# Keeping TensorE busy around the first feed-forward phase: filler matmuls, and a new order for the layer-0 output-projection weights and modulation columns

A Trainium2 kernel in Tile, reviewed for correctness before it was run.

## The reference

~~~python
import jax, jax.numpy as jnp
from jax import lax
import numpy as np
D_MODEL = 1024
BATCH = 1
SEQ = 256
DEPTH = 2
N_EVEN = (DEPTH + 1) // 2
N_ODD = DEPTH // 2
EPS = 1e-6
CHUNK = 128
A_WIDTH = D_MODEL // 2
A_GROUPS = 4
A_HD = A_WIDTH // A_GROUPS
B_WIDTH = D_MODEL // 2
POOL_WINDOWS = (2, 4, 8, 16)
B_GROUPS = len(POOL_WINDOWS)
B_HD = B_WIDTH // B_GROUPS
E_IN = 2 * A_WIDTH + B_WIDTH
E_OUT = A_WIDTH + B_WIDTH
C_WIDTH = D_MODEL // 2
CONV_W = 3
MLA_HEADS = 4
Q_LORA = 256
KV_LORA = 256
QK_NOPE = 128
QK_ROPE = 64
QK_HD = QK_NOPE + QK_ROPE
V_HD = 128
ROPE_THETA = 10000.0
Q_BLOCK = 128
O_IN = 3 * C_WIDTH + Q_LORA + KV_LORA + QK_ROPE
O_OUT = C_WIDTH + MLA_HEADS * V_HD
D_FF = 2816
N_EXPERTS = 8
TOP_K = 2
D_FF_EXPERT = 3584
kernel_name = "hybrid_gmlp_pool_conv_mla_moe_adaln"
def rmsnorm(x, w):
    xf = x.astype(jnp.float32)
    y = xf * lax.rsqrt(jnp.mean(xf * xf, axis=-1, keepdims=True) + EPS)
    return (y * w.astype(jnp.float32)).astype(x.dtype)
def layernorm(x, w, b):
    xf = x.astype(jnp.float32)
    mu = jnp.mean(xf, axis=-1, keepdims=True)
    var = jnp.mean(jnp.square(xf - mu), axis=-1, keepdims=True)
    y = (xf - mu) * lax.rsqrt(var + EPS)
    return (y * w.astype(jnp.float32) + b.astype(jnp.float32)).astype(x.dtype)
def swiglu(h, w_gu, w_down):
    g, u = jnp.split(h @ w_gu, 2, axis=-1)
    return (jax.nn.silu(g) * u) @ w_down
def mixer_a(uv, ln_w, ln_b, w_s, b_s):
    bsz, s, _ = uv.shape
    u, v = jnp.split(jax.nn.gelu(uv), 2, axis=-1)
    v = layernorm(v, ln_w, ln_b)
    v = v.reshape(bsz, s // CHUNK, CHUNK, A_GROUPS, A_HD)
    w = w_s * jnp.tril(jnp.ones((CHUNK, CHUNK), dtype=w_s.dtype))[None]
    sv = jnp.einsum('gts,bnsgd->bntgd', w, v) + b_s.T[None, None, :, :, None]
    return u * sv.reshape(bsz, s, A_WIDTH)
def mixer_b(p, w_grp, scale):
    bsz, s, _ = p.shape
    cs = jnp.pad(jnp.cumsum(p.astype(jnp.float32), axis=1), ((0, 0), (1, 0), (0, 0)))
    t = jnp.arange(s)
    pooled = []
    for gi, win in enumerate(POOL_WINDOWS):
        csg = cs[..., gi * B_HD:(gi + 1) * B_HD]
        hi = csg[:, 1:]
        lo = jnp.pad(csg, ((0, 0), (win - 1, 0), (0, 0)))[:, :s]
        count = jnp.minimum(t + 1, win).astype(jnp.float32)[None, :, None]
        pooled.append((hi - lo) / count)
    pooled = jnp.concatenate(pooled, axis=-1).astype(p.dtype) - p
    y = jnp.einsum('bsgd,gde->bsge', pooled.reshape(bsz, s, B_GROUPS, B_HD), w_grp)
    return y.reshape(bsz, s, B_WIDTH) * scale
def mixer_c(bch, conv_w):
    s = bch.shape[1]
    bg, cg, h = jnp.split(bch, 3, axis=-1)
    z = jnp.pad(cg * h, ((0, 0), (CONV_W - 1, 0), (0, 0)))
    conv = sum(conv_w[k] * z[:, k:k + s] for k in range(CONV_W))
    return bg * conv
def rope(x, positions):
    inv_freq = ROPE_THETA ** (-jnp.arange(0, QK_ROPE, 2, dtype=jnp.float32) / QK_ROPE)
    ang = positions.astype(jnp.float32)[..., None] * inv_freq
    cos = jnp.cos(ang)[:, :, None, :].astype(x.dtype)
    sin = jnp.sin(ang)[:, :, None, :].astype(x.dtype)
    x1, x2 = jnp.split(x, 2, axis=-1)
    return jnp.concatenate([x1 * cos - x2 * sin, x2 * cos + x1 * sin], axis=-1)
def mixer_d(cq, ckv, kpe, positions, q_a_norm, w_uq, kv_norm, w_ukv, q_norm_w, k_norm_w):
    bsz, s, _ = cq.shape
    q = (rmsnorm(cq, q_a_norm) @ w_uq).reshape(bsz, s, MLA_HEADS, QK_HD)
    kv = (rmsnorm(ckv, kv_norm) @ w_ukv).reshape(bsz, s, MLA_HEADS, QK_NOPE + V_HD)
    k_nope, v = kv[..., :QK_NOPE], kv[..., QK_NOPE:]
    k_pe = jnp.broadcast_to(kpe[:, :, None, :], (bsz, s, MLA_HEADS, QK_ROPE))
    k = jnp.concatenate([k_nope, k_pe], axis=-1)
    q = rmsnorm(q, q_norm_w)
    k = rmsnorm(k, k_norm_w)
    q = jnp.concatenate([q[..., :QK_NOPE], rope(q[..., QK_NOPE:], positions)], axis=-1)
    k = jnp.concatenate([k[..., :QK_NOPE], rope(k[..., QK_NOPE:], positions)], axis=-1)
    nb = s // Q_BLOCK
    qb = q.reshape(bsz, nb, Q_BLOCK, MLA_HEADS, QK_HD).transpose(1, 0, 2, 3, 4)
    key_pos = jnp.arange(s)
    sm_scale = QK_HD ** -0.5
    def block(args):
        qi, bi = args
        sc = jnp.einsum('bqhd,bkhd->bhqk', qi, k, preferred_element_type=jnp.float32) * sm_scale
        qpos = bi * Q_BLOCK + jnp.arange(Q_BLOCK)
        sc = jnp.where(key_pos[None, :] <= qpos[:, None], sc, -1e30)
        pr = jax.nn.softmax(sc, axis=-1).astype(v.dtype)
        return jnp.einsum('bhqk,bkhd->bqhd', pr, v)
    o = lax.map(block, (qb, jnp.arange(nb)))
    return o.transpose(1, 0, 2, 3, 4).reshape(bsz, s, MLA_HEADS * V_HD)
def moe_swiglu(h, router_w, w_gu, w_down):
    logits = (h @ router_w).astype(jnp.float32)
    top_v, top_i = lax.top_k(logits, TOP_K)
    wts = jax.nn.softmax(top_v, axis=-1)
    gates = jnp.einsum('bsk,bske->bse', wts, jax.nn.one_hot(top_i, N_EXPERTS, dtype=jnp.float32)).astype(h.dtype)
    y = jnp.zeros_like(h)
    for e in range(N_EXPERTS):
        y = y + gates[..., e:e + 1] * swiglu(h, w_gu[e], w_down[e])
    return y
def setup_inputs(seed: int = 0) -> dict:
    key = jax.random.key(seed)
    keys = jax.random.split(key, 40)
    ctr = [0]
    def nrm(shape, scale):
        k = keys[ctr[0]]
        ctr[0] += 1
        return jax.random.normal(k, shape, jnp.float32) * scale
    def gain(shape):
        return 1.0 + nrm(shape, 0.1)
    D = D_MODEL
    return {
        "x": nrm((BATCH, SEQ, D), 1.0),
        "c": nrm((BATCH, D), 1.0),
        "positions": jnp.broadcast_to(jnp.arange(SEQ, dtype=jnp.int32), (BATCH, SEQ)),
        "norm_mix_w": gain((DEPTH, D)),
        "norm_ffn_w": gain((DEPTH, D)),
        "ada_w": nrm((DEPTH, D, 6 * D), D ** -0.5),
        "ada_b": nrm((DEPTH, 6 * D), 0.02),
        "e_w_in": nrm((N_EVEN, D, E_IN), D ** -0.5),
        "a_ln_w": gain((N_EVEN, A_WIDTH)),
        "a_ln_b": nrm((N_EVEN, A_WIDTH), 0.02),
        "a_w_s": nrm((N_EVEN, A_GROUPS, CHUNK, CHUNK), CHUNK ** -0.5),
        "a_b_s": gain((N_EVEN, A_GROUPS, CHUNK)),
        "b_w_grp": nrm((N_EVEN, B_GROUPS, B_HD, B_HD), B_HD ** -0.5),
        "b_scale": gain((N_EVEN, B_WIDTH)),
        "e_w_out": nrm((N_EVEN, E_OUT, D), E_OUT ** -0.5),
        "ffn_w_gu": nrm((N_EVEN, D, 2 * D_FF), D ** -0.5),
        "ffn_w_down": nrm((N_EVEN, D_FF, D), D_FF ** -0.5),
        "o_w_in": nrm((N_ODD, D, O_IN), D ** -0.5),
        "c_conv_w": nrm((N_ODD, CONV_W, C_WIDTH), CONV_W ** -0.5),
        "q_a_norm": gain((N_ODD, Q_LORA)),
        "w_uq": nrm((N_ODD, Q_LORA, MLA_HEADS * QK_HD), Q_LORA ** -0.5),
        "kv_norm": gain((N_ODD, KV_LORA)),
        "w_ukv": nrm((N_ODD, KV_LORA, MLA_HEADS * (QK_NOPE + V_HD)), KV_LORA ** -0.5),
        "q_norm_w": gain((N_ODD, QK_HD)),
        "k_norm_w": gain((N_ODD, QK_HD)),
        "o_w_out": nrm((N_ODD, O_OUT, D), O_OUT ** -0.5),
        "router_w": nrm((N_ODD, D, N_EXPERTS), D ** -0.5),
        "moe_w_gu": nrm((N_ODD, N_EXPERTS, D, 2 * D_FF_EXPERT), D ** -0.5),
        "moe_w_down": nrm((N_ODD, N_EXPERTS, D_FF_EXPERT, D), D_FF_EXPERT ** -0.5),
    }
def reference(x, c, positions, norm_mix_w, norm_ffn_w, ada_w, ada_b,
              e_w_in, a_ln_w, a_ln_b, a_w_s, a_b_s, b_w_grp, b_scale, e_w_out,
              ffn_w_gu, ffn_w_down,
              o_w_in, c_conv_w, q_a_norm, w_uq, kv_norm, w_ukv, q_norm_w, k_norm_w,
              o_w_out, router_w, moe_w_gu, moe_w_down):
    c_act = jax.nn.silu(c)
    for layer in range(DEPTH):
        mod = c_act @ ada_w[layer] + ada_b[layer]
        sh_m, sc_m, g_m, sh_f, sc_f, g_f = [m[:, None, :] for m in jnp.split(mod, 6, axis=-1)]
        h = rmsnorm(x, norm_mix_w[layer]) * (1 + sc_m) + sh_m
        if layer % 2 == 0:
            i = layer // 2
            p = h @ e_w_in[i]
            ya = mixer_a(p[..., :2 * A_WIDTH], a_ln_w[i], a_ln_b[i], a_w_s[i], a_b_s[i])
            yb = mixer_b(p[..., 2 * A_WIDTH:], b_w_grp[i], b_scale[i])
            mix = jnp.concatenate([ya, yb], axis=-1) @ e_w_out[i]
        else:
            i = layer // 2
            p = h @ o_w_in[i]
            o0 = 3 * C_WIDTH
            o1 = o0 + Q_LORA
            o2 = o1 + KV_LORA
            yc = mixer_c(p[..., :o0], c_conv_w[i])
            yd = mixer_d(p[..., o0:o1], p[..., o1:o2], p[..., o2:], positions,
                         q_a_norm[i], w_uq[i], kv_norm[i], w_ukv[i], q_norm_w[i], k_norm_w[i])
            mix = jnp.concatenate([yc, yd], axis=-1) @ o_w_out[i]
        x = x + g_m * mix
        h = rmsnorm(x, norm_ffn_w[layer]) * (1 + sc_f) + sh_f
        if layer % 2 == 0:
            ffn = swiglu(h, ffn_w_gu[layer // 2], ffn_w_down[layer // 2])
        else:
            i = layer // 2
            ffn = moe_swiglu(h, router_w[i], moe_w_gu[i], moe_w_down[i])
        x = x + g_f * ffn
    return x
_drawn_inputs = setup_inputs
def setup_inputs(seed=0):
    import zlib
    import numpy as np
    out = dict(_drawn_inputs(seed))
    spreads = {}
    factors = {'a_ln_b': 3.388, 'q_a_norm': 3.818, 'q_norm_w': 4.895, 'k_norm_w': 5.889}
    for name, (base, spread) in spreads.items():
        noise = np.random.default_rng([zlib.crc32(name.encode()), seed]).standard_normal(out[name].shape)
        drawn = base * np.exp(spread * noise) if base else spread * noise
        out[name] = __import__('jax').numpy.asarray(drawn.astype(out[name].dtype))
    for name, factor in factors.items():
        out[name] = (out[name] * factor).astype(out[name].dtype)
    return out
~~~

## The kernel before

This version passed the check below.

Parts that the change does not touch are left out, as marked.

~~~python
from contextlib import ExitStack
import concourse.bass as bass
import concourse.tile as tile
from concourse import mybir
from concourse._compat import with_exitstack
F32 = mybir.dt.float32
F32R = mybir.dt.float32r
BF16 = mybir.dt.bfloat16
I32 = mybir.dt.int32
U32 = mybir.dt.uint32
AF = mybir.ActivationFunctionType
OP = mybir.AluOpType
AX = mybir.AxisListType
PSUM = bass.MemoryType.PSUM
D = 1024
S = 256
KD = 8
DFF = 2816
NE = 8
EFF = 3584
EPS = 1e-6
CH = 2048
RING = 5
RING2, RING3 = 8, 3
EARLY = 13
HB, LB = 6, 5
NJ = DFF // 128
K_NM, K_NF, K_AB, K_BS, K_CV, K_QA, K_KV = 0, 16, 32, 128, 132, 144, 146
K_QW, K_KW = 148, 149
RANKS = (7, 0, 3, 1, 4, 2, 5, 6)
CAPS = (64, 128, 64, 128, 64, 128, 64, 64)
K_CT = 150
NCOLS = 158
R_LW, R_LB, R_BS, R_CNT, R_QP, R_IF = 0, 512, 1024, 1536, 2048, 2176
NROWS = 2208
@with_exitstack
def trunk_kernel(ctx, tc, x_in, c_in, pos_in, cols_in, rows_in,
# ... lines 38 to 41 left out
    per = ctx.enter_context(tc.tile_pool(name="per", bufs=1))
    ring = ctx.enter_context(tc.tile_pool(name="ring", bufs=1))
    hl = ctx.enter_context(tc.tile_pool(name="hl", bufs=3))
    psA = ctx.enter_context(tc.tile_pool(name="psA", bufs=4, space=PSUM))
    psB = ctx.enter_context(tc.tile_pool(name="psB", bufs=2, space=PSUM))
    psT = ctx.enter_context(tc.tile_pool(name="psT", bufs=2, space=PSUM))
    dense = ctx.enter_context(ExitStack())
    wide = dense.enter_context(tc.tile_pool(name="wide", bufs=1))
    acols = dense.enter_context(tc.tile_pool(name="acols", bufs=1))
    xnp = dense.enter_context(tc.tile_pool(name="xnp", bufs=2))
    adp = dense.enter_context(tc.tile_pool(name="adp", bufs=2))
    ll = dense.enter_context(tc.tile_pool(name="ll", bufs=LB))
    class Phase:
        def __init__(self, name, side="left", **bufs):
            self.cm, self.bufs = tc.tile_pool(name=name, bufs=1, side=side, reuse_waits="tile"), bufs
# ... lines 57 to 61 left out
        def tile(self, shape, dt, tag=None, name=None):
            return self.p.tile(shape, dt, tag=tag or name, name=name, bufs=self.bufs.get(tag, 2 if tag else 1))
# ... lines 64 to 68 left out
    def take(dt):
        at = free.pop(0)
        t = at[0].tile([128, CH], dt, tag=at[1], name=nm("raw"))
        place_of[id(t)] = at
        return t
    def leave(t):
        free.append(place_of.pop(id(t)))
    def load(src, f):
        t = take(F32)
        sp.dma_start(t[:, :f], src)
        return t
    class Halves:
        def __init__(self, tag, bufs, f):
            self.f, self.t, self.tag, self.bufs = f // 2, [], tag, bufs
        def to(self, q):
            assert q == len(self.t)
            self.t.append((hl if self.tag == "H" else ll).tile([128, CH // 2], F32R, tag=self.tag, name=nm(self.tag), bufs=self.bufs))
# ... lines 86 to 115 left out
    def psa(n="pa"):
        return psA.tile([128, 512], F32, tag="A", name=nm(n))
    def psb(n="pb"):
        return psB.tile([128, 512], F32, tag="B", name=nm(n))
    def pst(n="pt"):
        return psT.tile([128, 512], F32, tag="T", name=nm(n))
    def all_partitions(row):
        return row.rearrange("o n -> (o n)").partition_broadcast(128)
    cact = wide.tile([128, D], F32, tag="w4", name="cact")
    sp.dma_start(cact, all_partitions(c_in[:, :]))
    cols = wide.tile([128, NCOLS], F32, name="cols")
    sp.dma_start(cols, cols_in)
    xs = []
    for i in range(2):
        t = per.tile([128, D], F32, name=f"x{i}")
        sp.dma_start(t, x_in[i * 128:(i + 1) * 128, :])
        xs.append(t)
    ident = per.tile([128, 128], F32, name="ident")
    iota = per.tile([128, 128], F32, name="iota")
    ones = wide.tile([128, 128], F32, name="ones")
    cmask = wide.tile([128, 256], F32, name="cmask")
    qkrow = wide.tile([128, 160], F32, name="qkrow")
    pos = per.tile([128, 2], I32, name="pos")
    router = wide.tile([128, KD, NE], F32, name="router")
    upper = wide.tile([128, 128], F32, name="upper")
    invf = qkrow[:, 128:160]
    gp.iota(iota, pattern=[[1, 128]], base=0, channel_multiplier=0, allow_small_or_imprecise_dtypes=True)
    dist = wide.tile([128, 128], F32, name="dist")
# ... lines 144 to 149 left out
    nhalf = per.tile([128, 8], F32, name="nhalf")
    vec.memset(nhalf, -0.5)
    act.activation(cact, cact, AF.Silu)
    ccol = wide.tile([128, KD], F32, name="ccol")
    act.activation(ccol, cols[:, K_CT:K_CT + KD], AF.Silu)
    quart = wide.tile([128, 1], F32, name="quart")
    vec.tensor_reduce(quart, ident[:, 0:128:32], AX.X, OP.add)
    mods = per.tile([128, 2, 48], F32, name="mods")
    def scale_col(layer, part, wcol, q):
        a = acols.tile([128, 2], F32, tag="acol", name=nm("acol"), bufs=8)
# ... lines 160 to 164 left out
    def gate_copy(pool, rows):
        g = pool.tile([128, D], F32, tag="w4", name=nm("grow"))
# ... lines 167 to 169 left out
    def gate_row(layer, part, n, ps):
        for q in range(4):
            j = part * 8 + n * 4 + q
            pe.transpose(ps[:, q * 128:(q + 1) * 128], mods[:, layer, j:j + 1].to_broadcast([128, 128]), ident)
        return ps
    cosn = wide.tile([128, 2, 2, 32], F32, name="cosn")
    def rotary():
        posf = sm.tile([128, 2], F32, name="posf")
        vec.tensor_copy(posf, pos)
        MAGIC = 12582912.0
        P1, P2, P3 = 6.28125, 0.0019350051879882812, 3.0199157663446332e-07
        ang = sm.tile([128, 2, 32], F32, name="ang")
        vec.tensor_tensor(ang, invf[:, None, :].to_broadcast([128, 2, 32]), posf[:, :, None].to_broadcast([128, 2, 32]), OP.mult)
        kk = sm.tile([128, 2, 32], F32, name="kk")
        rr = sm.tile([128, 2, 2, 32], F32, name="rr")
# ... lines 185 to 196 left out
    def normed():
        ss = [sm.tile([128, 4], F32, tag="ss", name=nm("ss")) for _ in range(2)]
        xn = [xnp.tile([128, D], F32, tag="xn", name=nm("xn")) for _ in range(2)]
        for i in range(2):
            for n in range(2):
                sq = adp.tile([128, 512], BF16, tag="junk", name=nm("sq"))
# ... lines 203 to 208 left out
    class HT:
        def __init__(self, pool, xn, layer, ffn, split_it=True):
            self.pool, self.xn, self.layer, self.split = pool, xn, layer, split_it
            self.sc, self.sh = (4, 3) if ffn else (1, 0)
            self.ps, self.out = {}, {}
            self.w = (K_NF if ffn else K_NM) + layer * 8
            if split_it:
                self.H = pool.tile([128, KD, S], F32R, tag="w8", name=nm("hH"))
                self.L = pool.tile([128, KD, S], F32R, tag="w8", name=nm("hL"))
            else:
                self.full = pool.tile([128, KD, S], F32, tag="w8", name=nm("hF"))
# ... lines 220 to 228 left out
        def evac(self, q, on_act=False, ac=None):
            ac = ac or scale_col(self.layer, self.sc, self.w, q)
            ps = self.ps.pop(q)
            sl = slice(q * 2, q * 2 + 2)
            dst = self.pool.tile([128, 2, S], F32, tag="w2", name=nm("hf")) if self.split else self.full[:, sl, :]
            for kk in range(2):
                j = self.sh * 8 + q * 2 + kk
                src, sh = ps[:, kk * 256:(kk + 1) * 256], mods[:, self.layer, j:j + 1]
                if on_act:
                    act.activation(dst[:, kk, :], src, AF.Identity, bias=sh, scale=ac[:, kk:kk + 1])
                else:
                    vec.tensor_scalar(dst[:, kk, :], src, ac[:, kk:kk + 1], sh, op0=OP.mult, op1=OP.add)
            if self.split:
                act.copy(self.H[:, sl, :], dst)
            self.out[q] = dst
        def low(self, q, eng):
            sl = slice(q * 2, q * 2 + 2)
            eng.tensor_tensor(self.L[:, sl, :], self.out.pop(q), self.H[:, sl, :].bitcast(F32), OP.subtract)
    def mm3_b(outs, ks, xH, xL, wH, wL, first, last, by_tile=False):
        tiles = list(enumerate(outs))
# ... lines 249 to 272 left out
    class Close:
        def __init__(self, pool, outs, parts, g):
            self.pool, self.outs, self.parts, self.g = pool, outs, parts, g
            self.ss = [per.tile([128, 4], F32, tag="ss", name=nm("ss"), bufs=2) for _ in range(2)]
# ... lines 277 to 286 left out
        def add(self, i, n):
            sl = slice(n * 512, (n + 1) * 512)
            t = self.pool.tile([128, 512], F32, tag="w2", name=nm("res"))
            vec.tensor_tensor(t, self.outs[i][n], self.g[:, sl], OP.mult)
            vec.tensor_tensor(xs[i][:, sl], xs[i][:, sl], t, OP.add)
        def square(self, i, n):
            sq = adp.tile([128, 512], BF16, tag="junk", name=nm("sq"))
# ... lines 294 to 309 left out
    acolf = per.tile([128, KD], F32, name="acolf")
    aR = wide.tile([128, KD, NE], F32, name="aR")
    shR = per.tile([128, NE], F32, name="shR")
    strict = per.tile([128, 128], BF16, name="strict")
    onesb = per.tile([128, 128], BF16, name="onesb")
    def router_parts():
        vec.scalar_tensor_tensor(acolf, mods[:, 1, 32:40], 1.0, cols[:, K_NF + 8:K_NF + 16], OP.add, OP.mult)
        vec.tensor_tensor(aR, router, acolf[:, :, None].to_broadcast([128, KD, NE]), OP.mult)
        vec.tensor_tensor(strict, upper, ident, OP.subtract)
        vec.memset(onesb, 1.0)
        shr = sm.tile([128, KD, NE], F32, name="shr")
        vec.tensor_tensor(shr, router, mods[:, 1, 24:32, None].to_broadcast([128, KD, NE]), OP.mult)
        shs = sm.tile([128, NE], F32, name="shs")
        vec.tensor_reduce(shs, shr.rearrange("p k e -> p e k"), AX.X, OP.add)
# ... lines 324 to 326 left out
    class Route:
        def __init__(self, lgp, ss):
            self.lgp, self.ss = lgp, ss
            t = lambda n, w, dt=F32: per.tile([128, 2, w], dt, name=n)
            self.stat = per.tile([128, 8, NE], F32, name="stat")
# ... lines 332 to 349 left out
        def place(self, i):
            maskb = self.maskb[:, i, :]
            ps = psb("ps")
            pe.matmul(ps[:, 0:8], strict, maskb, start=True, stop=(i == 0))
            if i:
                pe.matmul(ps[:, 0:8], onesb, self.maskb[:, 0, :], start=False, stop=True)
            vec.tensor_copy(self.posn[:, i, :], ps[:, 0:8])
        def counts(self):
            ps = psb("ps")
            for i in range(2):
                pe.matmul(ps[:, 0:8], onesb, self.maskb[:, i, :], start=(i == 0), stop=(i == 1))
            vec.tensor_copy(self.count, ps[:, 0:8])
        def gate(self):
            d, oh1, oh2 = self.d, self.oh1, self.oh2
            col = lambda n: d[:, :, n:n + 1].to_broadcast([128, 2, NE])
            vec.tensor_tensor(d[:, :, 0:1], self.m2[:, :, 0:1], self.m1[:, :, 0:1], OP.subtract)
            act.activation(d[:, :, 1:2], d[:, :, 0:1], AF.Exp)
# ... lines 367 to 372 left out
        def order(self, pool, ranks, caps):
            stat, pl = self.stat, lambda *w: pool.tile([128, *w], F32, name=nm("pl"))
# ... lines 375 to 377 left out
            vec.memset(key[:, 0:1], -100.0)
            vec.tensor_tensor(more, key[:, None, :].to_broadcast([128, NE, NE]),
                              key[:, :, None].to_broadcast([128, NE, NE]), OP.is_gt)
            vec.tensor_reduce(rank, more, AX.X, OP.add)
            vec.tensor_tensor(more, rank[:, None, :].to_broadcast([128, NE, NE]),
                              ranks[:, :, None].to_broadcast([128, NE, NE]), OP.is_equal)
            index = pool.tile([128, NE], I32, name="index")
            prod, placed = pool.tile([128, 8, NE, NE], F32, tag="w2", name="prod"), pl(8, NE)
            def by_place(lo, hi):
                vec.tensor_tensor(prod[:, lo:hi], stat[:, lo:hi, None, :].to_broadcast([128, hi - lo, NE, NE]),
                                  more[:, None, :, :].to_broadcast([128, hi - lo, NE, NE]), OP.mult)
                vec.tensor_reduce(placed[:, lo:hi, :], prod[:, lo:hi], AX.X, OP.add)
            by_place(6, 8)
# ... lines 391 to 394 left out
            over = pool.tile([128, 1], I32, name="over")
# ... lines 396 to 400 left out
    MAN = {mybir.EngineType.PE, mybir.EngineType.Activation, mybir.EngineType.DVE}
    order = []
    for q in range(4):
        order += [("ada", 0, 1, q), ("ada", 0, 0, q), ("vp", q)] + [("rows",)] * (q == 1)
    order += [("u", 0), ("mix0",)] + [("ada", 0, 2, q) for q in range(3)] + [("u", 1), ("ada", 0, 2, 3)]
    eos = [("eo", c) for c in (2, 3, 0, 1)]
    adas = [("ada", 0, p, q) for q in range(4) for p in (4, 3)]
    order += [(eos if c == "e" else adas).pop(0) for c in "eeaeaeaaaaaa"]
    order.insert(len(order) - 2, ("gu", 0))
    more = [("ada", l, p, q) for l, p in ((0, 5), (1, 1), (1, 0), (1, 2), (1, 4), (1, 3)) for q in range(4)]
    steps = []
    for m in range(NJ // 2):
# ... lines 413 to 416 left out
    for s_, st_ in enumerate(steps):
        if s_:
            order.append(st_)
        if s_ == 8:
            order.append(("pos",))
        if n < len(more) and n < (s_ - 1) * len(more) // 29:
            order.append(more[n])
            ffn_ada[s_] = more[n]
            n += 1
    assert n == len(more)
    order += [("lat", q) for q in range(4)] + [("cv", 0), ("uq",)]
    order += [("cv", 1), ("ukv",)]
    for c in range(2, 6):
        order += [("cv", c), ("ada", 1, 5, c - 2)]
    order += [("oo", c) for c in range(4)]
    srcs = {"vp": lambda q: ein_vp[q], "u": lambda c: ein_u[c], "eo": lambda c: eout[c],
            "ada": lambda l, p, q: ada_in[l, p, q], "gu": lambda j: fgu[j], "dn": lambda m: fdn[m],
            "lat": lambda q: oin_q[:, q * 2:q * 2 + 2, :], "cv": lambda c: oin_c[c], "uq": lambda: uq_in,
            "ukv": lambda: ukv_in, "oo": lambda c: oout[c]}
    place = {key: n for n, key in enumerate(order)}
    raws, smalls, fetched = {}, {}, [0]
    def fetch(upto):
        while fetched[0] < min(upto, len(order)):
            key = order[fetched[0]]
            fetched[0] += 1
            if key in smalls:
# ... lines 443 to 447 left out
    def raw_of(*key):
        fetch(place[key] + RING)
        return raws.pop(key)
    def split_of(*key):
        return split_raw(*raw_of(*key))
    def ada(l, p, q):
        half, end = ada_steps(l, p, q)
        half(0)
        half(1)
        end()
    def ada_steps(l, p, q):
        raw, _ = raw_of("ada", l, p, q)
        j = p * 8 + q * 2
        def half(a):
            junk = adp.tile([128, D], BF16, tag="junk", name=nm("junk"))
# ... lines 463 to 465 left out
    def ada_rows(l, p, q, *before):
        raw, _ = raw_of("ada", l, p, q)
        ps = psb()
        for kk in range(2):
            for g in range(4):
                k = g * 2 + kk
                pe.matmul(ps[g * 32:(g + 1) * 32, 0:256], ccol[:, k:k + 1].to_broadcast([128, 32]),
                          raw[:, k * 256:(k + 1) * 256], start=(kk == 0), stop=(kk == 1), skip_group_check=True)
        j = p * 8 + q * 2
        for f in before:
            f()
        row = adp.tile([128, 512], F32, tag="junk", name=nm("row"))[:, 0:256]
# ... lines 478 to 487 left out
    BD = [(0, 512), (512, 1024)]
    with Phase("mix0", w8=5, w4=5, w2=6) as pool:
        sm = pool
        lrow = pool.tile([128, 2048], F32, tag="w8", name="lrow")
        bands = pool.tile([128, 4, 3, 128], F32, tag="w8", name="bands")
        wsT = pool.tile([128, 4, 128], F32, tag="w2", name="wsT")
        wgrp = pool.tile([128, 4, 128], F32, tag="w2", name="wgrp")
# ... lines 495 to 521 left out
        for q in range(4):
            if q < 3:
                ht.flip(q + 1)
            ada(0, 1, q)
            ada(0, 0, q)
            ht.evac(q)
            w, _ = raw_of("vp", q)
# ... lines 529 to 536 left out
        hand.close()
        ada(0, 2, 0)
        ada(0, 2, 1)
        gp.tensor_tensor(wsT, wsT, upper[:, None, :].to_broadcast([128, 4, 128]), OP.mult)
        uT = pool.tile([128, 4, S], F32, tag="w4", name="uT")
        def gate_u(c):
            w, _ = raw_of("u", c)
            ps = psb()
            for cc in range(2):
                for k in range(KD):
# ... lines 547 to 551 left out
        for i in range(2):
            v = pool.tile([128, 512], F32, tag="v", name=nm("v"))
            act.activation(v, vp[0][i], AF.Gelu_apprx_tanh)
            vs.append(v)
        for i in range(2):
            p = pool.tile([128, 512], F32, tag="pp", name=nm("pp"))
# ... lines 558 to 560 left out
        for i in range(2):
            v = vs[i]
            st = sm.tile([128, 6], F32, tag="bn", name=nm("bn"))
            vec.bn_stats(st, v)
            mv = sm.tile([128, 2], F32, tag="mv", name=nm("mv"))
            vec.bn_aggr(mv, st)
            r = sm.tile([128, 1], F32, tag="lrs", name=nm("lrs"))
# ... lines 568 to 571 left out
            gp.tensor_tensor(v, v, lrow[:, R_LB:R_LB + 512], OP.add)
        ada(0, 2, 2)
        catH = pool.tile([128, KD, S], F32R, tag="w8", name="catH0")
        catL = pool.tile([128, KD, S], F32R, tag="w8", name="catL0")
        ybT = pool.tile([128, 4, S], F32, tag="w4", name="ybT")
        pooled = pool.tile([128, 4, S], F32, tag="w4", name="pooled")
# ... lines 578 to 599 left out
        act.activation(uT[:, 2:4, :], gu_ps, AF.Gelu_apprx_tanh)
        ada(0, 2, 3)
        we = [split_of("eo", 2)]
        svs = []
# ... lines 604 to 611 left out
        yaT = pool.tile([128, 4, S], F32, tag="w4", name="yaT")
        for g2 in range(2):
# ... lines 614 to 616 left out
            vec.tensor_tensor(y4, svs[g2].rearrange("p (g i t) -> p g i t", g=2, i=2),
                              bsrow[:, :, None, :].to_broadcast([128, 2, 2, 128]), OP.add)
            vec.tensor_tensor(yaT[:, sl, :], yaT[:, sl, :], uT[:, sl, :], OP.mult)
            store_hl(catH[:, sl, :], catL[:, sl, :], yaT[:, sl, :])
# ... lines 621 to 624 left out
            return (c * 2, c * 2 + 1), toks(catH), toks(catL), wcols(w[0], c * 2, D, BD), wcols(w[1], c * 2, D, BD)
        hand.enter_context(tc.manual_schedule(engines=MAN | {mybir.EngineType.Pool}))
        mm3_b(outs, *eo_part(2, we[0]), True, False)
        ada(0, 4, 0)
        r0, _ = raw_of("eo", 0)
        h0_, l0_ = high_part(r0, CH), Halves("L", LB, CH)
        l0_.less(0, r0, h0_)
        mm3_b(outs, *eo_part(3, we[1]), False, False)
        l0_.less(1, r0, h0_)
        ada(0, 3, 0)
        ac = {0: scale_col(0, 4, K_NF, 0)}
        r1, _ = raw_of("eo", 1)
        h1_, l1_ = high_part(r1, CH), Halves("L", LB, CH)
        l1_.less(0, r1, h1_)
        l1_.less(1, r1, h1_)
        cl0 = Close(pool, outs, [eo_part(0, (h0_, l0_)), eo_part(1, (h1_, l1_))], grow)
        xn = [xnp.tile([128, D], F32, tag="xn", name=nm("xn")) for _ in range(2)]
        cl0.products(0, 0)
        ada(0, 4, 1)
        cl0.add(0, 0)
        cl0.square(0, 0)
# ... lines 646 to 652 left out
        end()
        ac[1] = scale_col(0, 4, K_NF, 1)
        cl0.products(1, 0)
        cl0.scaled(0, xn[0])
# ... lines 657 to 665 left out
        H_ = [Halves("H", HB, CH)]
        L_ = [Halves("L", LB, CH)]
        ac[2] = scale_col(0, 4, K_NF, 2)
    with Phase("ffn", w8=2, w4=3, w2=3, aH=4, aL=4, sg=3) as pool:
        sm = pool
        ht = HT(pool, xn, 0, True)
        hH, hL = ht.H, ht.L
        for q in range(4):
            ht.flip(q, (0,), pst if q < 2 else psa)
        turn = ada_rows(0, 4, 3, turn)
        cl0.scaled(1, xn[1])
        H_[0].copy(0, raw[0])
        turn = ada_rows(0, 3, 3, turn)
        ac[3] = scale_col(0, 4, K_NF, 3)
        for q in range(4):
            ht.flip(q, (1,))
        ht.evac(0, True, ac[0])
        turn()
        ht.evac(1, False, ac[1])
        ht.low(0, vec)
        ht.evac(2, True, ac[2])
        H_[0].copy(1, raw[0])
        ht.low(1, vec)
        ht.evac(3, False, ac[3])
        ht.low(2, vec)
        ht.low(3, vec)
# ... lines 692 to 696 left out
        def gate_up(wh, wl, first):
            w = [[lambda k, u=u, t=t: t[:, k * 256 + u * 128:k * 256 + u * 128 + 128] for t in (wh, wl)] for u in range(2)]
            if not first:
                ps = psb()
                us = [ps[:, u * 256:(u + 1) * 256] for u in range(2)]
                for u in range(2):
                    mm3_a(us[u], *w[u], hH, hL)
                return us
            us = [bank()[:, 0:256] for bank in (psb, psa)]
            for k2 in range(4):
                for u in range(2):
# ... lines 708 to 714 left out
        for s_, st_ in enumerate(steps):
            wh, wl = ws.pop(s_)
            if st_[0] == "gu":
                us = gate_up(wh, wl, s_ == 0)
            else:
                m = st_[1]
                pair = [acts.pop(2 * m), acts.pop(2 * m + 1)]
                part = ((0, 1), lambda k, i, p=pair: p[k][0][:, i * 128:(i + 1) * 128],
                        lambda k, i, p=pair: p[k][1][:, i * 128:(i + 1) * 128], wcols(wh, 0, D, BD), wcols(wl, 0, D, BD))
# ... lines 724 to 731 left out
            if s_ in ffn_ada:
                ada(*ffn_ada[s_][1:])
            if st_[0] == "gu":
                sg = sm.tile([128, S], F32, tag="sg", name=nm("sg"))
                act.activation(sg, us[0], AF.Silu)
                vec.tensor_tensor(sg, sg, us[1], OP.mult)
                aH = pool.tile([128, S], F32R, tag="aH", name=nm("aH"))
                aL = pool.tile([128, S], F32R, tag="aL", name=nm("aL"))
# ... lines 740 to 746 left out
        xn = [xnp.tile([128, D], F32, tag="xn", name=nm("xn")) for _ in range(2)]
# ... lines 748 to 753 left out
        def lat_put(c, m):
            raw, f = lat_raw[c]
            for t, at, lo, hi in cuts(c * f, (c + 1) * f):
                if len(wlat[m]) == t:
                    wlat[m].append((hl, ll)[m].tile([128, D], F32R, tag="HL"[m], name=nm("HL"[m]), bufs=(HB, LB)[m]))
# ... lines 759 to 761 left out
                else:
                    vec.tensor_tensor(dst, src, wlat[0][t][:, at:at + hi - lo].bitcast(F32), OP.subtract)
        acs = [scale_col(1, 1, K_NM + 8, q) for q in range(4)]
        hand.enter_context(tc.manual_schedule(engines=MAN | {mybir.EngineType.Pool}))
        cl1.products(0, 0)
# ... lines 767 to 783 left out
    with Phase("mix1_late", w4=3, w2=2) as late, ExitStack() as early:
        sm = pool = early.enter_context(Phase("mix1", side="right", w8=2, w4=2, w2=7, cg=1, z=1, sq=1, cv=1, cb=1))
        hH = pool.tile([128, KD, S], F32R, tag="w8", name="hH1")
        hL = pool.tile([128, KD, S], F32R, tag="w8", name="hL1")
        lat = [[psa() for _ in range(2)] for _ in range(2)]
        LW = 576
        hf = {}
        def lat_h(i, half):
# ... lines 792 to 797 left out
            hf[i, half] = full = pool.tile([128, 4, 128], F32, tag="w2", name=nm("hf"))
# ... lines 799 to 823 left out
        lat_h(0, 1)
        grows = [gate_row(1, 2, n, psb()) for n in range(2)]
        lat_split(0, 0, 0)
        lat_split(0, 1, 0)
# ... lines 828 to 831 left out
        kpT = pool.tile([128, 2, 2, S], F32, name="kpT")
# ... lines 833 to 858 left out
        cl = [pool.tile([128, 512], F32, tag="w2", name=nm("cl")) for _ in range(2)]
# ... lines 860 to 863 left out
        cqT = [pool.tile([128, 2, S], F32R, tag="w2", name=f"cqT{q}") for q in range(4)]
        for q in range(2):
# ... lines 866 to 870 left out
            full = pool.tile([128, 2, S], F32, tag="w2", name=nm("cf"))
# ... lines 872 to 876 left out
        catcH = late.tile([128, 4, S], F32R, tag="w4", name="catcH")
        catcL = late.tile([128, 4, S], F32R, tag="w4", name="catcL")
        conv = {}
        def conv_mm(c, w):
            wh, wl = w
            ps2 = psb()
            for cc in range(2):
                mm3_a(ps2[:, cc * 256:(cc + 1) * 256], lambda k: wh[:, k * 256 + cc * 128:k * 256 + cc * 128 + 128],
                      lambda k: wl[:, k * 256 + cc * 128:k * 256 + cc * 128 + 128], hH, hL)
            conv[c] = ps2
        def conv_post(c):
            ps2 = conv.pop(c)
            for cc in range(2):
                ps = ps2[:, cc * 256:(cc + 1) * 256]
                ch, what = divmod(c * 2 + cc, 3)
                if what == 0:
                    conv["cg"] = cg = sm.tile([128, S], F32, tag="cg", name=nm("cg"))
                    act.copy(cg, ps)
                elif what == 1:
                    z = sm.tile([128, S + 2], F32, tag="z", name=nm("z"))
                    gp.memset(z[:, 0:2], 0.0)
                    vec.tensor_tensor(z[:, 2:], conv["cg"], ps, OP.mult)
                    conv["cv"] = cv = sm.tile([128, S], F32, tag="cv", name=nm("cv"))
# ... lines 900 to 903 left out
                else:
                    cv, b = conv["cv"], sm.tile([128, S], F32, tag="cb", name=nm("cb"))
# ... lines 906 to 910 left out
        kpe = pool.tile([128, 2, 64], F32, name="kpe")
        kvss = pool.tile([128, 2], F32, name="kvss")
        lss = pool.tile([128, 2, 2], F32, name="lss")
        for i in range(2):
            act.copy(kpe[:, i, :], lat[i][0][:, 256:320])
        for q in range(2):
            for i in range(2):
                sq = sm.tile([128, 256], BF16, tag="sq", name=nm("sq"))
                act.activation(sq, cl[i][:, q * 256:(q + 1) * 256], AF.Square, scale=1.0 / 16.0, accum_out=lss[:, q, i:i + 1])
        for i in range(2):
            sq = sm.tile([128, 256], BF16, tag="sq", name=nm("sq"))
            act.activation(sq[:, :64], kpe[:, i, :], AF.Square, accum_out=kvss[:, i:i + 1])
        lrs = pool.tile([128, 2, 2], F32, name="lrs")
        lmv = pool.tile([128, 2, 2], F32, name="lmv")
        vec.tensor_scalar(lmv, lss, EPS, None, op0=OP.add)
        gp.tensor_tensor(lrs, lmv, nhalf[:, 0:4].rearrange("p (q i) -> p q i", q=2), OP.pow)
        lr2 = pool.tile([128, 2, 2], F32, name="lr2")
        vec.tensor_tensor(lr2, lrs, lrs, OP.mult)
        SMS = 192.0 ** -0.5
        qn = pool.tile([128, 2, 4, 128], F32, name="qn")
        qp = pool.tile([128, 2, 4, 64], F32, name="qp")
        kp = pool.tile([128, 2, 4, 64], F32, name="kp")
        kv = pool.tile([128, 2, 4, 256], F32, name="kv")
        def squares(ss, src, w):
            for h in range(src.shape[1]):
                t = sm.tile([128, 128], BF16, tag="sqj", name=nm("sqj"))
                act.activation(t[:, :w], src[:, h, :], AF.Square, accum_out=ss[:, h:h + 1])
        def head_rstd(ss, extra, r, mul):
            a = sm.tile([128, 2, 4], F32, tag="hra", name=nm("hra"))
            vec.tensor_tensor(a, ss, lr2[:, r, :][:, :, None].to_broadcast([128, 2, 4]), OP.mult)
            if extra is not None:
                vec.tensor_tensor(a, a, extra[:, :, None].to_broadcast([128, 2, 4]), OP.add)
            vec.tensor_scalar(a, a, 1.0 / 192.0, EPS, op0=OP.mult, op1=OP.add)
            b = sm.tile([128, 2, 4], F32, tag="hrb", name=nm("hrb"))
            gp.tensor_tensor(b, a, nhalf.rearrange("p (i h) -> p i h", i=2), OP.pow)
            c = sm.tile([128, 2, 4], F32, tag="hrc", name=nm("hrc"))
            vec.scalar_tensor_tensor(c, b, mul, lrs[:, r, :][:, :, None].to_broadcast([128, 2, 4]), OP.mult, OP.mult)
            return b, c
        def rope(eng, dst, src, heads):
            c_ = lambda q: cosn[:, :, q, :][:, :, None, :].to_broadcast([128, 2, heads, 32])
            a, b = src[..., 0:32], src[..., 32:64]
            t1 = sm.tile([128, 2, heads, 32], F32, tag=f"rp{heads}", name=nm("rp"))
            t2 = sm.tile([128, 2, heads, 32], F32, tag=f"rq{heads}", name=nm("rq"))
            eng.tensor_tensor(t1, a, c_(0), OP.mult)
            eng.tensor_tensor(t2, b, c_(1), OP.mult)
            t3 = sm.tile([128, 2, heads, 32], F32, tag=f"rp{heads}", name=nm("rp"))
            t4 = sm.tile([128, 2, heads, 32], F32, tag=f"rq{heads}", name=nm("rq"))
# ... lines 958 to 961 left out
        kr = pool.tile([128, 2, 1, 64], F32, name="kr")
        gp.tensor_tensor(kr, kpe[:, :, None, :], qkrow[:, None, None, 64:128].to_broadcast([128, 2, 1, 64]), OP.mult)
        kr2 = pool.tile([128, 2, 1, 64], F32, name="kr2")
        rope(gp, kr2, kr, 1)
# ... lines 966 to 978 left out
        ssn = pool.tile([128, 2, 4], F32, name="ssn")
        ssp = pool.tile([128, 2, 4], F32, name="ssp")
# ... lines 981 to 985 left out
        for i in range(2):
            vec.tensor_tensor(qn[:, i], qn[:, i], rq[:, i, :, None].to_broadcast([128, 4, 128]), OP.mult)
            vec.tensor_tensor(qp[:, i], qp[:, i], rq[:, i, :, None].to_broadcast([128, 4, 64]), OP.mult)
        for i in range(2):
            for n in range(2):
# ... lines 991 to 993 left out
        w = split_of("cv", 2)
        ada(1, 5, 0)
        conv_post(1)
        conv_mm(2, w)
        for i in range(2):
            vec.tensor_tensor(qp[:, i], qp[:, i], qkrow[:, None, 0:64].to_broadcast([128, 4, 64]), OP.mult)
        rope(vec, qp, qp, 4)
        ssk = pool.tile([128, 2, 4], F32, name="ssk")
# ... lines 1002 to 1004 left out
        for i in range(2):
            vec.tensor_tensor(kv[:, i, :, 0:128], kv[:, i, :, 0:128], rk[:, i, :, None].to_broadcast([128, 4, 128]), OP.mult)
        for i in range(2):
            vec.tensor_tensor(kp[:, i], kr2[:, i].to_broadcast([128, 4, 64]),
                             rp_[:, i, :, None].to_broadcast([128, 4, 64]), OP.mult)
        w = split_of("cv", 3)
        ada(1, 5, 1)
        conv_post(2)
        conv_mm(3, w)
        w = split_of("cv", 4)
        ada(1, 5, 2)
        conv_post(3)
        wqk = pool.tile([128, 1], F32, name="wqk")
        vec.tensor_tensor(wqk, cols[:, K_QW:K_QW + 1], cols[:, K_KW:K_KW + 1], OP.mult)
        nT = []
        qpT = pool.tile([128, 2, S], F32, name="qpT")
        kn = kv[:, :, :, 0:128]
        def flip_heads(n_, p_):
            a = pool.tile([128, 4, S], F32, tag="w4", name=nm("nT"))
# ... lines 1024 to 1047 left out
        w = split_of("cv", 5)
        ada(1, 5, 3)
        flip_heads(kn, kp)
        conv_post(4)
        catdH = xnp.tile([128, 4, S], F32R, tag="xn", name="catdH")
        catdL = xnp.tile([128, 4, S], F32R, tag="xn", name="catdL")
        units = [(h2, i) for i in (1, 0) for h2 in range(2)]
        def scores(h2, i):
# ... lines 1056 to 1064 left out
            sc = sm.tile([128, 2, S], F32, tag="w2", name=nm("sc"))
            sv = sc[:, :, :nk]
            vec.tensor_tensor(sv, p3, cmask[:, None, 256 - nk:256].to_broadcast([128, 2, nk]), OP.add)
            mx = sm.tile([128, 2], F32, tag="mx", name=nm("mx"))
            vec.tensor_reduce(mx, sv, AX.X, OP.max, negate=True)
            sums = sm.tile([128, 2], F32, tag="sums", name=nm("sums"))
# ... lines 1071 to 1073 left out
        def weights(i, sv, sums):
# ... lines 1075 to 1082 left out
            prT = sm.tile([128, 512], F32, tag="w2", name=nm("prT"))
# ... lines 1084 to 1122 left out
        wo.append(split_of("oo", 3))
        lgp = [psb("lg"), psb("lg")]
        xT = {}
        def flip(i, n):
# ... lines 1127 to 1130 left out
            if (i, n) == (1, 0):
                t = turned.tile([128, 512], F32, tag="xT", name=nm("xT"))
            else:
                if n == 0 or i == 1:
                    xT["wide"] = wide.tile([128, D], F32, tag="w4", name=nm("xT"))
# ... lines 1136 to 1138 left out
        def use(i, n):
            t = xT.pop((i, n))
            for q in range(4):
                k = n * 4 + q
                pe.matmul(lgp[i][:, :NE], t[:, q, :], aR[:, k, :], start=(k == 0), stop=(k == KD - 1))
        cl_ = Close(pool, outs, [out_part(c, wo[c]) for c in (2, 3)], grow)
        idle = []
        def warm(n):
            if not idle:
                idle.append(psa("idle"))
            for _ in range(n):
                pe.matmul(idle[0], onesb, onesb[:, None, :].to_broadcast([128, 4, 128]), start=True, stop=True)
        route = Route(lgp, cl_.ss)
        keep = ctx.enter_context(Phase("keep", side="right", **{f"raw{n}": 1 for n in range(RING2)}))
        free[2:2] = [(keep, f"raw{n}") for n in range(RING2)]
        turned = early.enter_context(Phase("turned", side="right", xT=1))
        ys = [keep.tile([128, D], F32, name=f"y{i}") for i in range(2)]
# ... lines 1156 to 1190 left out
    with Phase("experts", w4=1, w2=2, aTL=1, hgH=1, hgL=1, hgS=1, P=1, Q=1, PT=4) as pool:
        sm = pool
        pool.tile([128, S], F32, tag="PT", name="PT")
        ranks, caps = pool.tile([128, NE], F32, name="ranks"), pool.tile([128, 2 * NE], F32, name="caps")
# ... lines 1195 to 1198 left out
        class Gather:
            def __init__(self, slots, cap, step):
                self.slots, self.cap, self.step = slots, cap, step
                self.P = pool.tile([128, 2, 128], F32, tag="P", name=nm("P"))
                self.Q = pool.tile([128, 2, 128], F32, tag="Q", name=nm("Q"))
                self.PT = pool.tile([128, S], F32R if cap == 128 else F32, tag="PT", name=nm("PT"))
                if cap == 128:
                    self.H = pool.tile([128, KD, 128], F32R, tag="hgH", name=nm("hgH"))
                    self.L = pool.tile([128, KD, 128], F32R, tag="hgL", name=nm("hgL"))
                else:
                    self.full = pool.tile([128, KD, 64], F32, tag="hgS", name=nm("hgS"))
                self.got = {}
            def rows(self, i):
                w = self.cap
                vec.tensor_scalar(self.P[:, i, :].rearrange("p (n w) -> p n w", w=w),
                                  iota[:, None, :w].to_broadcast([128, 128 // w, w]),
                                  self.slots[0][i], self.slots[1][i], op0=OP.is_equal, op1=OP.mult)
                vec.tensor_scalar(self.Q[:, i, :self.cap], self.P[:, i, :self.cap], cl_.ss[i][:, 3:4], None, op0=OP.mult)
# ... lines 1217 to 1224 left out
            def part(self, n):
                ps, w = self.got.pop(n), self.cap
                fl = sm.tile([128, self.step, w], F32, tag="w2", name=nm("hgf"))
                for kk in range(self.step):
# ... lines 1229 to 1285 left out
        def gated(g, u):
            sg = sm.tile([128, 512], F32, tag="w2", name=nm("msg"))
# ... lines 1288 to 1290 left out
        def flip(sg):
# ... lines 1292 to 1294 left out
            aH = pool.tile([128, 4, 128], F32R, tag="aTH", name=nm("aTH"))
            aL = pool.tile([128, 4, 128], F32R, tag="aTL", name=nm("aTL"))
# ... lines 1297 to 1303 left out
        def scatter_front(os_, n):
            og = sm.tile([128, 512], F32, tag="w2", name=nm("og"))
            oH = pool.tile([128, 4, 128], F32R, tag="aTH", name=nm("oH")).rearrange("p q t -> p (q t)")
            oL = pool.tile([128, 4, 128], F32R, tag="aTL", name=nm("oL")).rearrange("p q t -> p (q t)")
# ... lines 1308 to 1316 left out
        HALF = (slice(0, 64), slice(64, 128))
# ... lines 1318 to 1325 left out
        def gated2(g, u):
            sg = sm.tile([128, 256], F32, tag="w2", name=nm("msg"))
# ... lines 1328 to 1330 left out
        def flip2(sg):
# ... lines 1332 to 1334 left out
            a = pool.tile([128, 2, 2, 64], F32, tag="aTH", name=nm("aS"))
# ... lines 1336 to 1342 left out
        def scatter2_front(o):
            og = sm.tile([128, 512], F32, tag="w2", name=nm("og"))
# ... lines 1345 to 1371 left out
        LEAD = 4
# ... lines 1373 to 1385 left out
        AHEAD, FIRST = 3, seq.index(("LU", 1, 0, 0))
# ... lines 1387 to 1410 left out
        def run(ev):
            kind, p, j, c = ev
            w_, chunk = at(p), chunks.pop(ev)
            if kind == "LU":
                if c == 0 and p not in sums:
                    sums[p] = psa("g"), psa("u")
                up_chunk(sums[p], c, chunk, w_.g)
            elif kind == "LD":
                if (j, c) == (0, 0):
                    outs_[p] = psb("o0"), psb("o1")
                down_chunk(outs_[p], j, c, acts[p, j], chunk)
            elif kind == "SU":
# ... lines 1423 to 1474 left out
        grow2 = pool.tile([128, 512], F32, name="grow2")
# ... lines 1476 to 1517 left out
        with tc.If(nc.values_load(over[0:1, 0:1], min_val=0, max_val=1) > 0):
            with tc.For_i(0, 2 * NE, 1):
                oh = sm.tile([128, 2 * NE], F32, tag="oh", name="oh")
                vec.tensor_scalar(oh, iota[:, :2 * NE], most[:, 0:1], None, op0=OP.is_equal)
                vec.tensor_scalar(most[:, 0:1], most[:, 0:1], 1.0, None, op0=OP.add)
                pick = sm.tile([128, 16], F32, tag="pick", name="pick")
                jk = sm.tile([128, 2 * NE], F32, tag="jk", name="jk")
# ... lines 1525 to 1530 left out
                more = sm.tile([128, 2], I32, tag="more", name="more")
# ... lines 1532 to 1546 left out
def kernel(**inputs):
# ... lines 1548 to 1550 left out
    I = {k: np.asarray(v) for k, v in inputs.items()}
# ... lines 1552 to 1594 left out
    for name, a in arrays.items():
        a = cc(a)
        ins[f"in_{name}"] = a
        args.append(nc.dram_tensor(f"in_{name}", a.shape, mybir.dt.from_np(a.dtype), kind="ExternalInput").ap())
    args.append(nc.dram_tensor("out_0", (S, D), F32, kind="ExternalOutput").ap())
# ... lines 1600 to 1604 left out
~~~

## The change

The change tightens the passage from the layer-0 mixer to the dense feed-forward. The third output-projection chunk is fetched before the first feed-forward modulation chunk, and the modulation products move behind the work that prepares the projection weights, so the matmuls receive their operands sooner. A helper `unread` issues bf16 matmuls of ones into a bank nobody reads, which keeps TensorE active while it waits for the normalised activations. `onesb` is now filled at the start so that it is ready for these early uses, and `warm` shares the helper.

~~~diff
--- before.py
+++ after.py
@@ -311,13 +311,16 @@
     aR = wide.tile([128, KD, NE], F32, name="aR")
     shR = per.tile([128, NE], F32, name="shR")
     strict = per.tile([128, 128], BF16, name="strict")
     onesb = per.tile([128, 128], BF16, name="onesb")
+    vec.memset(onesb, 1.0)
+    def unread(ps, n):
+        for _ in range(n):
+            pe.matmul(ps, onesb, onesb[:, None, :].to_broadcast([128, 4, 128]), start=True, stop=True)
     def router_parts():
         vec.scalar_tensor_tensor(acolf, mods[:, 1, 32:40], 1.0, cols[:, K_NF + 8:K_NF + 16], OP.add, OP.mult)
         vec.tensor_tensor(aR, router, acolf[:, :, None].to_broadcast([128, KD, NE]), OP.mult)
         vec.tensor_tensor(strict, upper, ident, OP.subtract)
-        vec.memset(onesb, 1.0)
         shr = sm.tile([128, KD, NE], F32, name="shr")
         vec.tensor_tensor(shr, router, mods[:, 1, 24:32, None].to_broadcast([128, KD, NE]), OP.mult)
         shs = sm.tile([128, NE], F32, name="shs")
         vec.tensor_reduce(shs, shr.rearrange("p k e -> p e k"), AX.X, OP.add)
@@ -404,9 +407,9 @@
         order += [("ada", 0, 1, q), ("ada", 0, 0, q), ("vp", q)] + [("rows",)] * (q == 1)
     order += [("u", 0), ("mix0",)] + [("ada", 0, 2, q) for q in range(3)] + [("u", 1), ("ada", 0, 2, 3)]
     eos = [("eo", c) for c in (2, 3, 0, 1)]
     adas = [("ada", 0, p, q) for q in range(4) for p in (4, 3)]
-    order += [(eos if c == "e" else adas).pop(0) for c in "eeaeaeaaaaaa"]
+    order += [(eos if c == "e" else adas).pop(0) for c in "eeeaeaaaaaaa"]
     order.insert(len(order) - 2, ("gu", 0))
     more = [("ada", l, p, q) for l, p in ((0, 5), (1, 1), (1, 0), (1, 2), (1, 4), (1, 3)) for q in range(4)]
     steps = []
     for m in range(NJ // 2):
@@ -624,20 +627,20 @@
         def eo_part(c, w):
             return (c * 2, c * 2 + 1), toks(catH), toks(catL), wcols(w[0], c * 2, D, BD), wcols(w[1], c * 2, D, BD)
         hand.enter_context(tc.manual_schedule(engines=MAN | {mybir.EngineType.Pool}))
         mm3_b(outs, *eo_part(2, we[0]), True, False)
-        ada(0, 4, 0)
         r0, _ = raw_of("eo", 0)
         h0_, l0_ = high_part(r0, CH), Halves("L", LB, CH)
         l0_.less(0, r0, h0_)
         mm3_b(outs, *eo_part(3, we[1]), False, False)
+        ada(0, 4, 0)
         l0_.less(1, r0, h0_)
-        ada(0, 3, 0)
-        ac = {0: scale_col(0, 4, K_NF, 0)}
         r1, _ = raw_of("eo", 1)
         h1_, l1_ = high_part(r1, CH), Halves("L", LB, CH)
         l1_.less(0, r1, h1_)
         l1_.less(1, r1, h1_)
+        ada(0, 3, 0)
+        ac = {0: scale_col(0, 4, K_NF, 0)}
         cl0 = Close(pool, outs, [eo_part(0, (h0_, l0_)), eo_part(1, (h1_, l1_))], grow)
         xn = [xnp.tile([128, D], F32, tag="xn", name=nm("xn")) for _ in range(2)]
         cl0.products(0, 0)
         ada(0, 4, 1)
@@ -672,16 +675,19 @@
         hH, hL = ht.H, ht.L
         for q in range(4):
             ht.flip(q, (0,), pst if q < 2 else psa)
         turn = ada_rows(0, 4, 3, turn)
+        spare = psb("idle")
+        unread(spare, 3)
         cl0.scaled(1, xn[1])
         H_[0].copy(0, raw[0])
         turn = ada_rows(0, 3, 3, turn)
         ac[3] = scale_col(0, 4, K_NF, 3)
         for q in range(4):
             ht.flip(q, (1,))
         ht.evac(0, True, ac[0])
         turn()
+        unread(spare, 6)
         ht.evac(1, False, ac[1])
         ht.low(0, vec)
         ht.evac(2, True, ac[2])
         H_[0].copy(1, raw[0])
@@ -1145,10 +1151,9 @@
         idle = []
         def warm(n):
             if not idle:
                 idle.append(psa("idle"))
-            for _ in range(n):
-                pe.matmul(idle[0], onesb, onesb[:, None, :].to_broadcast([128, 4, 128]), start=True, stop=True)
+            unread(idle[0], n)
         route = Route(lgp, cl_.ss)
         keep = ctx.enter_context(Phase("keep", side="right", **{f"raw{n}": 1 for n in range(RING2)}))
         free[2:2] = [(keep, f"raw{n}") for n in range(RING2)]
         turned = early.enter_context(Phase("turned", side="right", xT=1))
~~~

## The check

The check is the build for the chip, then a run in the instruction-level simulator with its race detector on. The run must end, and the outputs must be finite and agree with the reference within bounds. The ways it can end:

A. it passes
B. a data race: two accesses to the same memory (SBUF, PSUM or DRAM) that nothing orders, a PSUM bank conflict among them
C. a semaphore race: a wait that different increments can meet, or an increment or clear that is not ordered with a wait and can change what the wait sees
D. deadlock or hang: instructions wait on each other for ever, whether the build finds the cycle, the simulator stops, or the run times out
E. NaN or inf turns up in an output or on the way
F. wrong values: finite, but they differ from the reference by more than the check allows
G. a read of memory that was never written or still holds another tile's data, or an access out of bounds
H. the build refuses the kernel: no space, an operand or instruction that the hardware rules do not allow, or a check of the builder such as low-precision accumulation
I. the chip stops the program with an error

## The review, before the run

**PSUM tag B: least trusted.** `psB` has `bufs=2`. `spare = psb("idle")` is first written by `unread(spare, 3)` and stays live until `unread(spare, 6)`. Between them `ada_rows(0, 3, 3, turn)` takes another `psb()`.

- Call the bank of `ada_rows(0, 4, 3, ...)` B1 and the bank of `ada_rows(0, 3, 3, ...)` B2. B2 is written before `for f in before: f()` runs the older turn.
- If `turn` works from the copied `row` into another pool, B1 is free once `row` is copied. The live set is then `spare` plus one bank, which is two of two.
- If `turn` writes its small product back into the unused columns of its own `ps`, B1 lives until that turn. B2 would then wait for B1 or `spare`, and both end later on TensorE. With TensorE in manual order that is a slot deadlock at build.
- The body of `turn` is not shown. `pst` is nearly excluded as its target, because both T banks are held by `ht.flip(q, (0,), pst if q < 2 else psa)` until `evac`.
- `psa` has room: two flips leave two of four banks once the `Close` additions have read the old outputs.
- Choosing `psb` for the filler fits a turn that does not hold its B bank, but no visible line proves it.

After `unread(spare, 6)` the bank is free for `us = [bank()[:, 0:256] for bank in (psb, psa)]`, so no later B user is starved.

**Fetch order.** `"eeeaeaaaaaaa"` still has four e and eight a. The order is eo2, eo3, eo0, ada(4,0), eo1, ada(3,0), then the rest. The code consumes eo0, ada(0,4,0), eo1, ada(0,3,0), which matches. `order.insert(len(order) - 2, ("gu", 0))` still lands before the last two modulation chunks.

**Raw ring.** Let eo0 be entry p.

- `ada(0, 4, 0)` is entry p+1 and fetches through p+5. With five places, p+5 should reuse r0's place, while `l0_.less(1, r0, h0_)` is still to come in the code.
- The load runs on the sync queue, which is not in `MAN`. Tile makes it wait for r0's last reader.
- VectorE reaches that reader after `ada(0, 4, 0)`, which needs only p+1, already fetched. There is no cycle.
- The passing version already does this: `H_[0].copy(1, raw[0])` appears to read gu0 after two later `ada_rows` fetches.
- r1's two `less` calls precede `ada(0, 3, 0)`, so its reuse is plain.

**Split halves.** L has five places. eo2 and eo3 take four and `l0_.less(0)` takes the fifth. `l0_.less(1)` and `l1_.less(0)` need eo2's halves, and `l1_.less(1)` needs one of eo3's. Both matmul groups are issued earlier. H has six places, and eo1 needs eo2's. This order is unchanged.

**Modulation values.** `scale_col(0, 4, K_NF, 0)` still follows `ada(0, 4, 0)`. The shift columns from `ada(0, 3, 0)` are ready well before `ht.evac(0, True, ac[0])`.

**`onesb`.** It is in `per` and is filled by `vec.memset(onesb, 1.0)` right after its declaration. It is not written again, so `place`, `counts` and `warm` see the same ones. No unwritten read arises.

**Filler matmul.** The operand shapes are those `warm` already used: 128 by 128 bf16 stationary, 512 moving columns, one fp32 bank. Each has `start=True`, so repeated writes overwrite. The Trainium skill's PSUM page says such a start clears status bits only in its own bank and quadrants, and `spare` is a whole bank. No other engine reads it, so a bank collision needs an unordered reuse, which the tile release covers.

**Numerics.** Only the order of independent work changes; the filler results reach no output.

Chances: A 0.55, B 0.02, C 0.01, D 0.37, E 0.01, F 0.01, G 0.01, H 0.02, I 0.00.

Forecast: A.

## The result

The version deadlocked.

~~~text
DeadlockException: Deadlock detected!
Tile pb_159_779 (needed by I-780, InstMatmult from kernel.py::475) is waiting for a slot of tag 'B' of pool 'psB' (bufs=2); all of that tag's slots are held by idle_156_769, pb_154_755.
Tile raw_153_753 (needed by I-754, InstDMACopy from kernel.py::78) is waiting for a slot of tag 'raw3' of pool 'ring' (bufs=1); all of that tag's slots are held by raw_124_623.
Tile raw_169_838 (needed by I-839, InstDMACopy from kernel.py::78) is waiting for a slot of tag 'raw0' of pool 'ring' (bufs=1); all of that tag's slots are held by raw_137_682.
Tile raw_180_902 (needed by I-903, InstDMACopy from kernel.py::78) is waiting for a slot of tag 'raw1' of pool 'ring' (bufs=1); all of that tag's slots are held by raw_142_715.
Tile raw_189_969 (needed by I-970, InstDMACopy from kernel.py::78) is waiting for a slot of tag 'raw2' of pool 'ring' (bufs=1); all of that tag's slots are held by raw_145_731.
Tile raw_199_1037 (needed by I-1038, InstDMACopy from kernel.py::78) is waiting for a slot of tag 'raw4' of pool 'ring' (bufs=1); all of that tag's slots are held by raw_158_777.
If the tiles on a line above must be live at the same time, raise bufs= for their tag or give some of them another tag.
  line 1605, in kernel: with tile.TileContext(nc) as tc:
~~~

## The repair

A later version passed the same check. Against the failing version:

~~~diff
--- before.py
+++ after.py
@@ -670,29 +670,27 @@
         L_ = [Halves("L", LB, CH)]
         ac[2] = scale_col(0, 4, K_NF, 2)
     with Phase("ffn", w8=2, w4=3, w2=3, aH=4, aL=4, sg=3) as pool:
         sm = pool
         ht = HT(pool, xn, 0, True)
         hH, hL = ht.H, ht.L
         for q in range(4):
             ht.flip(q, (0,), pst if q < 2 else psa)
         turn = ada_rows(0, 4, 3, turn)
-        spare = psb("idle")
-        unread(spare, 3)
         cl0.scaled(1, xn[1])
         H_[0].copy(0, raw[0])
         turn = ada_rows(0, 3, 3, turn)
         ac[3] = scale_col(0, 4, K_NF, 3)
         for q in range(4):
             ht.flip(q, (1,))
         ht.evac(0, True, ac[0])
         turn()
-        unread(spare, 6)
+        unread(psb("idle"), 5)
         ht.evac(1, False, ac[1])
         ht.low(0, vec)
         ht.evac(2, True, ac[2])
         H_[0].copy(1, raw[0])
         ht.low(1, vec)
         ht.evac(3, False, ac[3])
         ht.low(2, vec)
         ht.low(3, vec)
         for q in range(2):
~~~

## Which parts matter

Each of these was run through the same check:

- only the part of the repair at lines 689 to 689 (from `unread(spare, 6)`) of the failing version: passed the check

## Why

**The fault.** `spare = psb("idle")` takes a bank of tag B, and its two uses, `unread(spare, 3)` and `unread(spare, 6)`, stand on either side of `ada_rows(0, 3, 3, turn)`. That call takes its own B bank through `ps = psb()`. The pool has `bufs=2`.

**Code order.** The middle number in the tile names appears to rise in code order, although `nm` is left out.
- `pb_154_755` is the bank of `ada_rows(0, 4, 3, turn)`, the first holder.
- `idle_156_769` is `spare`, the second holder. It is first written by `unread(spare, 3)`.
- `pb_159_779` is the bank of `ada_rows(0, 3, 3, turn)`, the waiter. Its first write is the matmul I-780, inside the loop of `ada_rows`.

**Why neither holder lets go.** `ada_rows` defers its last step. It returns a turn, and the next call runs that turn at `for f in before:`, after its own matmuls. The turn of `ada_rows(0, 4, 3, turn)` therefore comes after I-780 in the code. The tool lists `pb_154_755` as still held, which fits a turn that still uses that bank. The last use of `spare` is `unread(spare, 6)`, on TensorE and later still.

At I-780 three B banks must be live: the pending turn's bank, `spare` and the new one. There are two. TensorE is in the hand-ordered set `MAN`, so it cannot pass I-780 to reach the instructions that would free a bank. Before the change, the pending bank and the new one made exactly two.

**The ring lines follow from this.** `raw_153_753` and `raw_158_777` come just before `pb_154_755` and `pb_159_779`, so they appear to be the prefetches of those two calls. Counting five places back, `raw_124_623` should be the `("gu", 0)` chunk, which `H_[0].copy(1, raw[0])` reads past the stuck point. `raw_137_682` should be the operand of the stuck matmuls. The other three lines name holders that should be later chunks, whose readers also stand past the stuck point.

**The repair.** The run of parts decides. Changing only `unread(spare, 6)` to `unread(psb("idle"), 5)` passed, with `spare = psb("idle")` and `unread(spare, 3)` still in place. `spare` then ends after its three matmuls, so `pb_159_779` can take its slot. The late filler takes a fresh bank after the last `turn()`. Nothing reads the filler, so two short tiles serve as well as one long one.

This is a cure, because the number of live B banks returns to two. Deleting the early filler is not needed for the check. The count of 5 instead of 6 does not bear on slots.

The repair leaves the new string `"eeeaeaaaaaaa"`, the moved `ada` calls, the earlier `vec.memset(onesb, 1.0)` and the shared `unread`. The repaired version passes with all of them, so they do not cause the deadlock by themselves.

The message suggests a larger `bufs=`. The pools already take 4 + 2 + 2 = 8 banks, and the Trainium skill's PSUM page gives eight banks per partition. One more B bank would have to come from psA or psT (not run).

**Not settled.** The body of the turn is left out. That it uses its own bank is inferred from the tool naming `pb_154_755` as a holder.

## On a chip

The fault stops the build while slots are assigned, so no program reaches a chip. This rests on the tool's `DeadlockException`, raised at `with tile.TileContext(nc) as tc:`.

## The review in hindsight

The review found the right place and wrote out the cause: "If `turn` writes its small product back into the unused columns of its own `ps`, B1 lives until that turn. B2 would then wait for B1 or `spare`, and both end later on TensorE." It gave D 0.37 and still chose A.

The step that went wrong is "Choosing `psb` for the filler fits a turn that does not hold its B bank, but no visible line proves it." That takes the changed line as evidence of its own safety.

The turn's body was left out, so certainty was not available, but the visible lines leaned the other way. `psb()` gives 512 columns and the visible matmuls of `ada_rows` fill only its columns `0:256`, which leaves half the bank free for the turn's result. The review had itself nearly excluded `pst`. The loop `for f in before:` after the matmuls already makes two banks overlap when a turn holds its own, so a third tile held across the call has no slot.

The review was right that the fetch order and the raw ring make no cycle of their own. The ring waits in the message are followers.

## What to carry to other kernels

When a change adds a tile to a tag with few slots, list every tile of that tag that is live between the new tile's first and last use, counting work that a helper defers into its next call. A scratch bank that nobody reads still holds its slot until its last write, so check whether each burst can take a fresh one, and count the live tiles again at each; ending the early tile before the next `ada_rows` was enough to pass here. In a deadlock message with many lines, look first for the slot whose holders end after the waiter on the same hand-ordered engine; the other waits may only follow from it.
